# A change to a kernel

A Trainium2 kernel in raw Bass. Each change is traced through the code before it is run; then its result is given, and at the end why.

## The inputs

From the reference program:

~~~python
D_MODEL = 1024
BATCH = 1
SEQ = 256
DEPTH = 2
GRID_W = 64
HEAD_DIM = 64
QB = 128
N_BRANCH = 4
BRANCH_W = 256
A_HEADS = 4
A_KV_HEADS = 2
B_HEADS = 4
NA_ROWS = 8
NA_COLS = 16
C_HEADS = 4
C_KV_HEADS = 2
WINDOW = 128
D_HEADS = 4
MLA_Q_RANK = 192
MLA_KV_RANK = 128
MLA_NOPE = 64
MLA_ROPE = 32
MLA_V = 64
D_FF = 4 * D_MODEL
ROPE_THETA = 10000.0
EPS = 1e-6
IN_SPLITS = (
    A_HEADS * HEAD_DIM, A_KV_HEADS * HEAD_DIM, A_KV_HEADS * HEAD_DIM,
    B_HEADS * HEAD_DIM, B_HEADS * HEAD_DIM, B_HEADS * HEAD_DIM,
    C_HEADS * HEAD_DIM, C_KV_HEADS * HEAD_DIM, C_KV_HEADS * HEAD_DIM,
    MLA_Q_RANK, MLA_KV_RANK, MLA_ROPE,
)
IN_W = sum(IN_SPLITS)
kernel_name = "hybrid_gated_parallel_encoder"
_drawn_inputs = setup_inputs
def setup_inputs(seed: int = 0) -> dict:
    key = jax.random.key(seed)
    ks = jax.random.split(key, 24)
    def nrm(k, shape, scale):
        return jax.random.normal(k, shape, jnp.float32) * scale
    D = D_MODEL
    return {
        "x": nrm(ks[0], (BATCH, SEQ, D), 1.0),
        "norm1_g": 1.0 + nrm(ks[1], (DEPTH, D), 0.05),
        "w_in": nrm(ks[2], (DEPTH, D, IN_W), D ** -0.5),
        "w_gate": nrm(ks[3], (DEPTH, D, N_BRANCH * D), D ** -0.5),
        "b_gate": nrm(ks[4], (DEPTH, N_BRANCH * D), 0.1),
        "a_q_norm_g": 1.0 + nrm(ks[5], (DEPTH, HEAD_DIM), 0.05),
        "a_k_norm_g": 1.0 + nrm(ks[6], (DEPTH, HEAD_DIM), 0.05),
        "b_rel_bias": nrm(ks[7], (DEPTH, B_HEADS, 2 * NA_ROWS - 1, 2 * NA_COLS - 1), 0.5),
        "c_sink": nrm(ks[8], (DEPTH, C_HEADS), 0.5),
        "d_q_norm_g": 1.0 + nrm(ks[9], (DEPTH, MLA_Q_RANK), 0.05),
        "d_kv_norm_g": 1.0 + nrm(ks[10], (DEPTH, MLA_KV_RANK), 0.05),
        "d_w_uq": nrm(ks[11], (DEPTH, MLA_Q_RANK, D_HEADS * (MLA_NOPE + MLA_ROPE)), MLA_Q_RANK ** -0.5),
        "d_w_ukv": nrm(ks[12], (DEPTH, MLA_KV_RANK, D_HEADS * (MLA_NOPE + MLA_V)), MLA_KV_RANK ** -0.5),
        "w_branch": nrm(ks[13], (DEPTH, N_BRANCH, BRANCH_W, D), BRANCH_W ** -0.5),
        "w_o": nrm(ks[14], (DEPTH, D, D), D ** -0.5),
        "norm2_g": 1.0 + nrm(ks[15], (DEPTH, D), 0.05),
        "w_ff1": nrm(ks[16], (DEPTH, D, D_FF), D ** -0.5),
        "w_ff2": nrm(ks[17], (DEPTH, D_FF, D), D_FF ** -0.5),
        "final_g": 1.0 + nrm(ks[18], (D,), 0.05),
    }
def setup_inputs(seed=0):
    import zlib
    import numpy as np
    out = dict(_drawn_inputs(seed))
    spreads = {}
    factors = {'b_gate': 4.381,
     'a_q_norm_g': 8.0,
     'a_k_norm_g': 8.0,
     'c_sink': 8.0,
     'd_q_norm_g': 8.0,
     'd_kv_norm_g': 6.391}
    for name, (base, spread) in spreads.items():
        noise = np.random.default_rng([zlib.crc32(name.encode()), seed]).standard_normal(out[name].shape)
        drawn = base * np.exp(spread * noise) if base else spread * noise
        out[name] = __import__('jax').numpy.asarray(drawn.astype(out[name].dtype))
    for name, factor in factors.items():
        out[name] = (out[name] * factor).astype(out[name].dtype)
    return out
~~~

## The kernel

This version passes the check below. Parts that the changes do not touch are left out, as marked.

~~~python
from contextlib import ExitStack
import numpy as np
import concourse.bass as bass
from concourse import mybir
F32 = mybir.dt.float32
F32R = mybir.dt.float32r
ALU = mybir.AluOpType
ACT = mybir.ActivationFunctionType
AX = mybir.AxisListType.X
P = 128
D = 1024
SEQ = 256
T = SEQ // P
KD = D // P
DEPTH = 2
GRID_W = 64
ROWS = SEQ // GRID_W
HD = 64
H = 4
NB = 4
NA_ROWS, NA_COLS = 8, 16
BIAS_ROW = 2 * NA_COLS - 1
# ... lines 23 to 25 left out
QR, KVR, ROPE = 192, 128, 32
DQ = HD + ROPE
# ... lines 28 to 30 left out
AQ, AK, AV, BQ, BK, BV, CQ, CK, CV, DCQ, DCKV, DKR, IN_W = np.cumsum(
    [0, 256, 128, 128, 256, 256, 256, 256, 128, 128, QR, KVR, ROPE]).tolist()
IN_N = 8
IN_C = IN_W // IN_N
GATE_N = 4 * NB
# ... lines 36 to 48 left out
POS = {name: c for c, name in enumerate(CHUNKS)}
RAW, RING = 2, 4
AHEAD = 3
WMAX = KD * IN_C
assert NC % RING == 0 and NC % RAW == 0
MLP_LOOP = POS["f1", 1]
# ... lines 55 to 62 left out
HEADS = [(n, hh if n % 2 else (hh % 2) * 2 + hh // 2, hh // 2, hh % 2) for n in range(NB) for hh in range(H)]
# ... lines 64 to 81 left out
G1, G2, GQ, GKV = 0, KD, 2 * KD, 2 * KD + 2
NCOL = GKV + 1
VECTORS = {G1: KD, G2: KD, GQ: 1, GQ + 1: 1, GKV: 1}
C_ID = 0
# ... lines 86 to 88 left out
C_WIN = C_DIST + T * SEQ
C_N = C_WIN + GRID_W
# ... lines 91 to 101 stand in the diff
    tok = np.arange(SEQ)
    def rot(pos, half):
        inv = np.power(np.float32(10000.0), -np.arange(half, dtype=np.float32) / np.float32(half))
# ... lines 105 to 107 left out
    rc, rs = rot(tok // GRID_W, HD // 4)
# ... lines 109 to 114 left out
    kc = np.arange(GRID_W)[None, :]
# ... lines 116 to 123 left out
def trunk_kernel(nc, x, norm1_g, w_in, w_gate, b_gate, a_q_norm_g, a_k_norm_g, b_rel_bias, c_sink,
# ... lines 125 to 127 left out
    with ctx:
# ... lines 129 to 132 left out
        def sem(name):
            return ctx.enter_context(nc.semaphore(name))
        raw = sb("raw", [P, RAW, 2, WMAX // 2])
        w_hi = sb("w_hi", [P, RING, WMAX], F32R)
        w_lo = sb("w_lo", [P, RING, WMAX], F32R)
        xs = sb("xs", [P, T, D])
        act_hi = sb("act_hi", [P, KD, SEQ], F32R)
        act_lo = sb("act_lo", [P, KD, SEQ], F32R)
        qkv = sb("qkv", [P, T, IN_W])
# ... lines 142 to 167 left out
        vec_rows = sb("vec_rows", [DEPTH * NCOL, P])
        vec_all = sb("vec_all", [P, DEPTH * NCOL])
        gate_row = sb("gate_row", [P, 2, 512])
# ... lines 171 to 174 left out
        warm = sb("warm", [P, 1])
        mean = sb("mean", [P, NPC])
        rstd = sb("rstd", [P, T])
# ... lines 178 to 192 left out
        ident = cst[:, C_ID:C_ID + P]
# ... lines 194 to 199 left out
        bank_w = ps("bank_w", [P, 2, 512])
        bank_acc = ps("bank_acc", [P, 4, 512])
        bank_o = ps("bank_o", [P, 512])
        bank_x = ps("bank_x", [P, 512])
        first_u = [bank_w[:, 0, 0:SEQ], bank_o[:, 0:SEQ]]
        mix_banks = [bank_o[:, :], bank_x[:, :], bank_acc[:, 2, :], bank_acc[:, 3, :]]
        turn_banks = [bank_o[:, :], bank_x[:, :], bank_acc[:, 0, :], bank_acc[:, 1, :]]
        landed = [[sem(f"landed{r}_{h}") for h in range(2)] for r in range(RAW)]
# ... lines 208 to 217 stand in the diff
        half_ready = sem("half_ready")
        x_ready = sem("x_ready")
        mean_ready = sem("mean_ready")
        rstd_ready = sem("rstd_ready")
        h_ready = sem("h_ready")
        h_right_ready = sem("h_right_ready")
        root_row_ready = sem("root_row_ready")
        root_turned = sem("root_turned")
        h_turned = sem("h_turned")
        h_hi_ready = sem("h_hi_ready")
        h_lo_ready = sem("h_lo_ready")
        in_half = sem("in_half")
        in_act = sem("in_act")
        in_dve = sem("in_dve")
# ... lines 232 to 249 left out
        gate_read = sem("gate_read")
# ... lines 251 to 277 left out
        vec_ready = sem("vec_ready")
# ... lines 279 to 282 left out
        def vec(at, l):
            a = next(v for v, n in VECTORS.items() if v <= at < v + n)
            col = DEPTH * a + l * VECTORS[a] + at - a
            return vec_all[:, col:col + 1]
# ... lines 287 to 290 left out
        def in_bank(j, t, l):
            return j if l and j < 2 else t
        def split_view(buf, c):
            return buf[:, c % RING, 0:chunk_cols(c)]
        def gate_slot(n, q):
            return big[:, (4 * n + q) % 8, :]
        def loads_of_half(c):
            return 2 if CHUNKS[c][0] == "y" and CHUNKS[c][1] % 2 == 0 else 1
        def k_view(buf, c, k):
            return split_view(buf, c).rearrange("p (k n) -> p k n", k=k)
# ... lines 301 to 305 left out
        def landed_count(l, c, h, g=0):
            here = [16 * loads_of_half(b) for b in range(c % RAW, NC, RAW)]
            return l * sum(here) + 16 * (4 // RAW) * g + sum(here[:c // RAW + 1])
        def hi_count(l, c, h, g=0):
            return l * (2 * NC) + 8 * g + (2 * c + h + 1)
        def lo_count(l, c, g=0):
            return l * (2 * NC) + 8 * g + (2 * c + 2 + 2 * RAW)
        def used_count(l, c, g=0):
            return l * NC + 4 * g + (c + 1 + RING)
# ... lines 315 to 322 stand in the diff
                done = landed[c % RAW][h]
                dst = raw_half(c, h)
                if kind == "gate":
                    k = KD // 2 * (i % 2) + 2 * h
                    src = w_gate.rearrange("l (k p) (c n) -> l c p k n", p=P, n=512)[l, i // 2]
                    sp.dma_start(dst.rearrange("p (k n) -> p k n", k=2), src[:, k:k + 2, :]).then_inc(done, 16)
                elif kind in ("in", "f1"):
                    w, n = {"in": (w_in, IN_C), "f1": (w_ff1, 256)}[kind]
                    src = w.rearrange("l (k p) (c n) -> l c p k n", p=P, n=n)[bass.ds(l, 1), bass.ds(i + 2 * g, 1)]
                    src = src.rearrange("o a p k n -> (o a p) k n")[:, h * KD // 2:(h + 1) * KD // 2, :]
                    sp.dma_start(dst.rearrange("p (k n) -> p k n", k=KD // 2), src).then_inc(done, 16)
                elif kind == "y":
                    if i % 2:
                        src = w_branch.rearrange("l m (k p) n -> l m k p n", p=P)[:, i, h][bass.ds(l, 1)]
                        sp.dma_start(dst, src.rearrange("o p n -> (o p) n")).then_inc(done, 16)
                    else:
                        for b in range(2):
                            src = w_branch.rearrange("l m (b k p) n -> l m b k p n", b=2, k=2)[:, i, b, h][bass.ds(l, 1)]
                            sp.dma_start(dst[b * HD:(b + 1) * HD, :], src.rearrange("o p n -> (o p) n")).then_inc(done, 16)
                else:
                    w = {"o": w_o, "f2": w_ff2}[kind]
                    src = w.rearrange("l (c k p) n -> l c k p n", p=P, k=2)[:, :, h][bass.ds(l, 1), bass.ds(i + 2 * g, 1)]
                    sp.dma_start(dst, src.rearrange("o a p n -> (o a p) n")).then_inc(done, 16)
# ... lines 346 to 353 stand in the diff
                        load(c, l, g)
                for c in range(MLP_LOOP + 4 * MLP_TURNS, NC):
# ... lines 356 to 362 stand in the diff
        @block.gpsimd
        def _(pool):
# ... lines 365 to 376 left out
            pool.wait_ge(rows_clear, 1)
            for at, a, b in ((GQ, 0, P), (GQ + 1, P, QR)):
                pool.dma_start(vec_rows[DEPTH * at:DEPTH * (at + 1), 0:b - a], d_q_norm_g[:, a:b]).then_inc(d_rows_landed, 16)
# ... lines 380 to 385 left out
            def norm(k, l):
                for t in range(T):
# ... lines 388 to 393 left out
                    nc.gpsimd.tensor_tensor(rstd[:, t:t + 1], total, neg_half[:, 0:1], ALU.pow).then_inc(rstd_ready, 1)
            def gate_bias(l, g):
                row = b_gate[bass.ds(l, 1), g * 512:(g + 1) * 512]
                pool.dma_start(gate_row[:, g % 2, :], row.to_broadcast([P, 512])).then_inc(gate_row_landed[g % 2], 16)
            def bias_run(l, r):
                at = (NA_ROWS - 4 + r) * BIAS_ROW + NA_COLS - GRID_W
                tables = b_rel_bias[bass.ds(l, 1), 0]
                src = bass.AP(tensor=tables.tensor, offset=tables.offset + at,
                              ap=[[1, GRID_W], [(2 * NA_ROWS - 1) * BIAS_ROW, H], [1, RUN]])
# ... lines 403 to 411 stand in the diff
                    pool.dma_start(cst[:, C_ID + P:], table[:, C_ID + P:]).then_inc(cst_landed, 16)
                pool.dma_start(gain_qk[:, 0, :], a_q_norm_g[bass.ds(l, 1), :].to_broadcast([P, HD])).then_inc(gains_landed, 16)
                pool.dma_start(gain_qk[:, 1, :], a_k_norm_g[bass.ds(l, 1), :].to_broadcast([P, HD])).then_inc(gains_landed, 16)
                pool.dma_start(sink[:, :], c_sink[bass.ds(l, 1), :].to_broadcast([P, H])).then_inc(sink_landed, 16)
                pool.wait_ge(w_hi_ready, hi_count(l, 4, 1))
# ... lines 417 to 420 left out
                pool.wait_ge(w_hi_ready, hi_count(l, 5, 1))
                bias_run(l, 1)
                pool.wait_ge(sink_landed, l * 16 + 16)
                nc.gpsimd.tensor_tensor(nsink[:, :], sink[:, :], neg_one[:, :], ALU.mult).then_inc(nsink_ready, 1)
                pool.wait_ge(w_hi_ready, hi_count(l, 6, 1))
                pool.dma_start(w_uq[:, 0, :], uq[0:P, :]).then_inc(lat_landed, 16)
# ... lines 427 to 432 stand in the diff
                    blocks = bass.AP(tensor=run.tensor, offset=run[:, hd, :].offset,
                                     ap=[run.ap[0], [BIAS_ROW, SLOTS], [1, GRID_W]])
                    ins = nc.gpsimd.tensor_tensor(bias[:, hd, :, :], blocks,
                                                  window.unsqueeze(1).to_broadcast([P, SLOTS, GRID_W]), ALU.add)
# ... lines 437 to 440 left out
                for g in range(2, GROUPS):
                    pool.wait_ge(gate_read, l * GATE_N + 2 * (g - 1))
                    gate_bias(l, g)
                norm(2 * l + 1, l)
            pool.dma_start(scratch[:, 0:D], final_g.rearrange("(o d) -> o d", o=1).to_broadcast([P, D])).then_inc(final_g_landed, 16)
            norm(2 * DEPTH, DEPTH)
# ... lines 447 to 456 stand in the diff
                    return
                for h in range(2):
                    split_hi_half(c, h, l, g)
            def split_hi_half(c, h, l, g=0):
                act.wait_ge(w_used, l * NC + 4 * g + (c + 1))
                act.wait_ge(landed[c % RAW][h], landed_count(l, c, h, g))
                nc.scalar.activation(half_view(w_hi, c, h), raw_half(c, h),
                                     ACT.Copy).then_inc(w_hi_ready, 1)
# ... lines 465 to 494 stand in the diff
                    return
                act.wait_ge(x_turned, l * NX + (X_JOBS.index(name) + 1))
                x2 = bank_x[:, :].rearrange("p (b s) -> p b s", b=2)
                if name == "bq":
                    ins = nc.scalar.activation(qT[1].rearrange("p b (t s) -> p b t s", t=T), mirrored(x2), ACT.Copy)
                elif name in ("aq", "cq"):
                    ins = nc.scalar.activation(qT["abc".index(name[0])], x2, ACT.Copy)
                elif name == "bk":
                    ins = nc.scalar.activation(kT[1], x2, ACT.Copy)
# ... lines 504 to 509 stand in the diff
                elif name == "lkv":
                    ins = nc.scalar.activation(latT[:, 2, :], x2[:, 0, :], ACT.Copy, scale=vec(GKV, l))
                elif name in ("uq0", "uq1"):
# ... lines 513 to 515 left out
                    ins = nc.scalar.activation(qd[:, t, :, :].rearrange("p h d -> p (h d)"), bank_x[:, 0:H * DQ], ACT.Copy)
# ... lines 517 to 526 left out
            def exps(i, l):
                n, hd, _, _ = HEADS[i]
# ... lines 529 to 535 left out
                scale = (DQ if n == 3 else HD) ** -0.5
# ... lines 537 to 540 left out
            def normalise_second(i, l):
                b = i % 2
                act.wait_ge(rsum_ready, l * NH + (i + 1))
                nc.scalar.activation(prob[:, b, 1, :], prob[:, b, 1, :], ACT.Copy,
                                     scale=rsum[:, b, 1:2]).then_inc(prob_second_ready, 1)
# ... lines 546 to 552 left out
            def heads_hi(i, l):
                n, _, blk, half = HEADS[i]
# ... lines 555 to 559 left out
                dst, src = part_hi[:, n % 2, blk, :], bank_o[:, blk * SEQ:(blk + 1) * SEQ]
                if n == 1:
                    dst, src = dst.rearrange("p (t s) -> p t s", t=T), mirrored(src)
                nc.scalar.activation(dst, src, ACT.Copy).then_inc(o_hi_ready, 1)
            def gate(i, l):
                g, t = divmod(i, 2)
                z = gate_slot(g // 2, 2 * t + g % 2)
                act.wait_ge(gate_read, l * GATE_N + (i + 1))
                nc.scalar.activation(z, z, ACT.Tanh, scale=0.5).then_inc(gate_tanh, 1)
            def mix_hi(q, l):
                t, m = divmod(q, 2)
                kcs = slice(m * KD // 2, (m + 1) * KD // 2)
                act.wait_ge(mix_turned, l * 4 + (q + 1))
                nc.scalar.activation(act_hi[:, kcs, t * P:(t + 1) * P], mix_banks[q].rearrange("p (k s) -> p k s", s=P),
                                     ACT.Copy, scale=0.5).then_inc(mix_hi_ready, 1)
# ... lines 575 to 577 left out
                nc.scalar.activation(part_hi[:, b, :, :].rearrange("p k s -> p (k s)"), relu[b],
                                     ACT.Square).then_inc(u_hi_ready, 1)
            square_sum(0, 0)
# ... lines 581 to 603 stand in the diff
                    for i in pair_heads(HEAD_OUT, s):
                        heads_hi(i, l)
# ... lines 606 to 655 left out
            for t in range(T):
                act.wait_ge(rstd_ready, 2 * T * DEPTH + t + 1)
                act.wait_ge(gained, t + 1)
                nc.scalar.activation(h[:, t, 512:D], h[:, t, 512:D], ACT.Copy,
                                     scale=rstd[:, t:t + 1]).then_inc(h_right_ready, 1)
        @block.vector
        def _(dve):
            link = [0]
            def chained(ins, l):
                link[0] += 1
# ... lines 666 to 672 stand in the diff
                    return
                for hf in range(2):
                    split_lo_half(c, hf, l, g)
            def split_lo_half(c, hf, l, g=0):
# ... lines 677 to 688 stand in the diff
                    at, tok = (kc % 2) * SEQ + t * P, slice(t * P, (t + 1) * P)
# ... lines 690 to 700 stand in the diff
                if p == NPC - 1:
                    dve.wait_ge(w_used, used_count((k - 1) // 2, POS[last_chunk]))
                else:
                    dve.wait_ge(acc_done, (NPC - 1) * (k - 1) + p + 1)
                t, a, b = PIECES[p]
                bank = bank_acc[:, 2 * t + a // 512, a % 512:a % 512 + b - a]
                nc.vector.tensor_tensor(xs[:, t, a:b], xs[:, t, a:b], bank, ALU.add).then_inc(x_ready, 1)
            qk_a = scratch[:, 0:T * 384].rearrange("p (t c) -> p t c", t=T)
            rot_a = scratch[:, T * 384:2 * T * 384].rearrange("p (t c) -> p t c", t=T)
            def a_squares(l):
                dve.wait_ge(in_act, l * IN_N + 2)
                dve.wait_ge(in_dve, l * IN_N + 2)
                chained(nc.vector.tensor_tensor(qk_a, qkv[:, :, AQ:AV], qkv[:, :, AQ:AV], ALU.mult), l)
                nc.vector.tensor_reduce(ss_a[:, :, :].rearrange("p t h -> p (t h)"),
                                        qk_a.rearrange("p t (h d) -> p (t h) d", d=HD), AX, ALU.add).then_inc(ss_a_ready, 1)
            def a_norm(l):
# ... lines 717 to 719 left out
                for t in range(T):
                    src, dst = (v[:, t, :].rearrange("p (h d) -> p h d", d=HD) for v in (qkv[:, :, AQ:AV], qk_a))
                    for a, b, step, to in ((0, 4, 2, 0), (1, 4, 2, 2), (4, 6, 1, 4)):
                        scale = rs_a[:, t, a:b:step]
# ... lines 724 to 817 left out
            def normalise(i, l):
                n, _, _, _ = HEADS[i]
# ... lines 820 to 829 left out
            def heads_lo(i, l):
                n, _, blk, half = HEADS[i]
# ... lines 832 to 834 left out
                dst, src = part_lo[:, n % 2, blk, :], bank_o[:, blk * SEQ:(blk + 1) * SEQ]
                hi = f32(part_hi[:, n % 2, blk, :])
                if n == 1:
                    dst, src, hi = dst.rearrange("p (t s) -> p t s", t=T), mirrored(src), hi.rearrange("p (t s) -> p t s", t=T)
                nc.vector.tensor_tensor(dst, src, hi, ALU.subtract).then_inc(o_lo_ready, 1)
            def mix_lo(q, l):
                t, m = divmod(q, 2)
                dve.wait_ge(mix_hi_ready, l * 4 + (q + 1))
                hi, lo = (a[:, m * KD // 2:(m + 1) * KD // 2, t * P:(t + 1) * P] for a in (act_hi, act_lo))
                nc.vector.scalar_tensor_tensor(out=lo, in0=mix_banks[q].rearrange("p (k s) -> p k s", s=P), scalar=0.5,
                                               in1=f32(hi), op0=ALU.mult, op1=ALU.subtract).then_inc(mix_lo_ready, 1)
            def gate_add(i, l):
                g, t = divmod(i, 2)
                if t == 0:
                    dve.wait_ge(gate_row_landed[g % 2], 16 * (l * GROUPS // 2 + g // 2 + 1))
# ... lines 850 to 857 stand in the diff
                    if q < 3:
                        dve.wait_ge(y_done, l * 12 + (3 * n + q + 1))
                    else:
                        dve.wait_ge(w_used, used_count(l, POS["y", n]))
                    y = bank_w[:, W_AT["y", n, q] % 2, :]
                    g = gate_slot(n, q)
                    if n == 0:
                        nc.vector.scalar_tensor_tensor(out=mix[:, q, :], in0=g, scalar=1.0, in1=y, op0=ALU.add,
                                                       op1=ALU.mult).then_inc(y_read, 1)
                        continue
                    k = 4 * (n - 1) + q
                    nc.vector.scalar_tensor_tensor(out=tmp[:, k % 2, :], in0=g, scalar=1.0, in1=y, op0=ALU.add,
                                                   op1=ALU.mult).then_inc(y_read, 1)
                    dve.wait_ge(y_read, l * 16 + (k + 5))
                    nc.vector.tensor_tensor(mix[:, q, :], mix[:, q, :], tmp[:, k % 2, :], ALU.add).then_inc(mixed, 1)
            def mlp(i, l, g=0):
                b = i % 2
                dve.wait_ge(w_used, used_count(l, POS["f1", i], g))
# ... lines 876 to 880 left out
                else:
                    ins = nc.vector.scalar_tensor_tensor(out=relu[b].rearrange("p (d s) -> p d s", d=2),
                                                         in0=bank_w[:, b, :].rearrange("p (d s) -> p d s", d=2), scalar=0.0,
                                                         in1=root_row[:, :].unsqueeze(1).to_broadcast([P, 2, SEQ]),
                                                         op0=ALU.max, op1=ALU.mult)
                ins.then_inc(relu_ready, 1)
                dve.wait_ge(relu_ready, l * FF_N + 2 * g + (i + 1))
                nc.vector.tensor_tensor(sq[b], relu[b], relu[b], ALU.mult).then_inc(u_squared, 1)
                dve.wait_ge(u_squared, l * FF_N + 2 * g + (i + 1))
                dve.wait_ge(u_hi_ready, l * FF_N + 2 * g + (i + 1))
# ... lines 891 to 907 stand in the diff
                    if s == 2:
                        a_squares(l)
# ... lines 910 to 921 left out
                        heads_lo(i, l)
                    if kind == "y" and j < NB - 1:
# ... lines 924 to 933 stand in the diff
                        a_rotate(l)
                    if kind != "y":
                        for c in SPLIT_AT[s]:
                            split_lo(c, l)
# ... lines 938 to 970 left out
                with dve.Fori(0, MLP_TURNS) as g:
                    for i in (1, 2):
                        split_lo(POS["f1", i] + AHEAD - 1, l, g)
                        mlp(i, l, g)
                        split_lo(POS["f2", i - 1] + AHEAD - 1, l, g)
                split_lo(POS["f2", FF_N - 1], l)
                mlp(FF_N - 1, l)
                k, last = 2 * l + 2, ("f2", FF_N - 1)
                if l + 1 < DEPTH:
                    split_lo(0, l + 1)
# ... lines 981 to 992 stand in the diff
                dve.wait_ge(x_ready, added_count(k, p))
                half = slice(m * 512, (m + 1) * 512)
                return nc.vector.tensor_tensor(h[:, t, half], xs[:, t, half], scratch[:, half], ALU.mult)
            def scale_gained(t):
                dve.wait_ge(rstd_ready, 2 * T * DEPTH + t + 1)
                dve.wait_ge(gained, t + 1)
                nc.vector.tensor_scalar(h[:, t, 0:512], h[:, t, 0:512], rstd[:, t:t + 1], None, ALU.mult).then_inc(h_ready, 1)
# ... lines 1000 to 1011 left out
        def _(pe):
# ... lines 1013 to 1017 left out
            def split_product(dst, sides, start, stop, lo_counts=None):
                for k, (s_hi, s_lo, m_hi, m_lo) in enumerate(sides):
                    if lo_counts is not None:
                        pe.wait_ge(h_lo_ready, lo_counts[k])
# ... lines 1022 to 1024 left out
                    ins = nc.tensor.matmul(dst, s_lo, m_hi, start=False, stop=last)
                return ins
            def turn(src, t, k, kcs):
                for kc in kcs:
                    if k and t and kc % 2 == 0:
                        pe.wait_ge(h_lo_ready, k * 2 * KD + (kc + 2))
                    at = (kc % 2) * SEQ + t * P
# ... lines 1032 to 1042 stand in the diff
                turn(xs, t, k, range(a // P, b // P))
            def small(step, l):
                name = X_STEP.get(step)
# ... lines 1046 to 1053 left out
                if name == "bq":
                    pe.wait_ge(in_act, l * IN_N + -(-BV // IN_C))
                    pe.wait_ge(in_dve, l * IN_N + -(-BV // IN_C))
                if name == "ck":
                    pe.wait_ge(in_act, l * IN_N + IN_N)
# ... lines 1059 to 1067 left out
                if name in ("aq", "bq", "bk", "cq"):
                    src = {"aq": qkv[:, :, AQ:AK], "bq": qkv[:, :, BQ:BK], "bk": qkv[:, :, BK:BV], "cq": cq_order}[name]
# ... lines 1070 to 1094 left out
            def scores(j, l):
# ... lines 1096 to 1100 left out
                for t in range(T):
                    keys = slice(t * SEQ, (t + 1) * SEQ)
                    for half in range(2):
                        if n == 3:
                            q, k = qT[3][0:DQ, 2 * blk + half, :], kT[3][0:DQ, 2 * blk + half, :]
                        else:
                            rows = slice(half * HD, (half + 1) * HD)
# ... lines 1108 to 1111 left out
            def turn_prob(i, l):
# ... lines 1113 to 1117 left out
                for kt in range(T):
                    for t in range(T):
                        at = kt * SEQ + t * P
                        ins = nc.tensor.transpose(bank_acc[:, 2 + b, at:at + P], prob[:, b, t, kt * P:(kt + 1) * P], ident)
                ins.then_inc(prob_turned, 1)
            def values(j, l):
                n, _, blk, _ = HEADS[2 * j]
# ... lines 1125 to 1139 left out
            def project(j, t, l, kcs=range(KD), lo_counts=None):
                hi, lo = k_view(w_hi, j, KD), k_view(w_lo, j, KD)
                tok = slice(t * P, (t + 1) * P)
                sides = [(act_hi[:, kc, tok], act_lo[:, kc, tok], hi[:, kc, :], lo[:, kc, :]) for kc in kcs]
# ... lines 1144 to 1154 stand in the diff
                    pe.wait_ge(w_lo_ready, 2 + hf + 1 + 2 * RAW)
                    project(1, 0, 0, kcs)
                pe.wait_ge(in_dve, 1)
                project(1, 1, 0)
            def project_next_layer(l):
                left, right = range(0, KD // 2), range(KD // 2, KD)
# ... lines 1161 to 1169 stand in the diff
                pe.wait_ge(in_act, l * IN_N + 2)
                project(1, 1, l)
            def project_both(j, l):
                pe.wait_ge(w_lo_ready, lo_count(l, j))
                pe.wait_ge(in_act, l * IN_N + j)
                if j == 2:
                    pe.wait_ge(in_dve, l * IN_N + 1)
                project(j, 0, l)
                pe.wait_ge(in_dve, l * IN_N + j)
                project(j, 1, l)
            def bank_free(job, l):
                k = W_AT[job]
                if k < 2:
                    pe.wait_ge((in_act, in_dve)[k], l * IN_N + IN_N)
# ... lines 1184 to 1189 left out
            def feature_block(dst, c, d, kcs=range(KD), lo_counts=None):
                hi, lo = k_view(w_hi, c, KD), k_view(w_lo, c, KD)
# ... lines 1192 to 1197 left out
            def gate(i, l):
                g, t = divmod(i, 2)
                tok = slice(t * P, (t + 1) * P)
                bank_free(("gate", g, t), l)
                for half in range(2):
                    c = POS["gate", 2 * g + half]
                    hi, lo = k_view(w_hi, c, KD // 2), k_view(w_lo, c, KD // 2)
# ... lines 1205 to 1237 left out
            def token_sum(c, a_hi, a_lo, p, start, stop, ks=(0, 1)):
                hi, lo = k_view(w_hi, c, 2), k_view(w_lo, c, 2)
                t, a, b = p
                tok, dst = slice(t * P, (t + 1) * P), bank_acc[:, 2 * t + a // 512, a % 512:a % 512 + b - a]
# ... lines 1242 to 1264 left out
            def mlp_out(i, l, g=0):
# ... lines 1266 to 1271 left out
                ins.then_inc(w_used, 1)
            def mlp_out_last(l):
                a, b = FF_N - 2, FF_N - 1
                def part(i, p, ks=(0, 1)):
                    return token_sum(POS["f2", i], part_hi[:, i % 2], part_lo[:, i % 2], PIECES[p], False,
                                     i == b and ks[-1] == 1, ks)
                pe.wait_ge(w_lo_ready, lo_count(l, POS["f2", a]))
                pe.wait_ge(u_lo_ready, l * FF_N + (a + 1))
                part(a, 0)
                part(a, 1)
                pe.wait_ge(w_lo_ready, lo_count(l, POS["f2", b]))
                pe.wait_ge(u_lo_ready, l * FF_N + (b + 1))
# ... lines 1284 to 1297 stand in the diff
                                     c == 0, c == 3)
                k = 2 * l + 1
                for c in range(4):
                    pe.wait_ge(mix_lo_ready, l * 4 + (c // 2 + 1))
                    pe.wait_ge(w_lo_ready, lo_count(l, POS["o", c]))
# ... lines 1303 to 1311 left out
                part(0, 3).then_inc(w_used, 1)
                turn_x(k, 0)
                turn_x(k, 1)
                for c in range(1, 4):
                    ins = part(c, 2)
                ins.then_inc(acc_done, 1)
                part(1, 3).then_inc(w_used, 1)
# ... lines 1319 to 1335 stand in the diff
                    kind, j = CHUNKS[s]
                    small((s, 0), l)
# ... lines 1338 to 1377 left out
~~~

## The check

Each version is built for the chip and then run in the instruction-level simulator with its race detector on. The run must end, and the outputs must be finite and agree with the reference within bounds. A version can fail by a data race, a semaphore race, a deadlock, NaN or inf, wrong values, a read of memory that it has not written, or a refusal by the build. The simulator fills memory that was never written with NaN and refuses most reads of bytes that still belong to an earlier tile.

## Change 1, to the kernel above

~~~diff
--- before.py
+++ after.py
@@ -91,11 +91,12 @@
 NK = 2 * DEPTH + 1
 PIECES = [(0, 0, 512), (0, 512, D), (1, 0, 512), (1, 512, D)]
 NPC = len(PIECES)
-PIECE_OF_FIRST = [(0, 0, D), (1, 0, D)]
+PIECES_OF_FIRST = [(0, 0, 512), (1, 0, 512), (0, 512, D), (1, 512, D)]
 def pieces(k):
-    return PIECES if k else PIECE_OF_FIRST
+    return PIECES if k else PIECES_OF_FIRST
 def summed_count(k, p):
     return sum(len(pieces(j)) for j in range(k)) + p + 1
+FIRST_TURNED = [3, 4, 7, 8]
 def added_count(k, p):
     return NPC * (k - 1) + p + 1
 def constants():
@@ -208,10 +209,11 @@
         w_hi_ready = sem("w_hi_ready")
         w_lo_ready = sem("w_lo_ready")
         w_used = sem("w_used")
-        x_landed = [sem(f"x_landed{t}") for t in range(T)]
+        x_landed = [[sem(f"x_landed{t}_{m}") for m in range(2)] for t in range(T)]
         ident_landed = sem("ident_landed")
         cst_landed = sem("cst_landed")
         rows_landed = sem("rows_landed")
+        later_rows_landed = sem("later_rows_landed")
         d_rows_landed = sem("d_rows_landed")
         rows_clear = sem("rows_clear")
         rows_turned = sem("rows_turned")
@@ -315,8 +317,10 @@
         block = ctx.enter_context(nc.Block())
         @block.sync
         def _(sp):
-            for t in range(T):
-                sp.dma_start(xs[:, t, :], x[0, t * P:(t + 1) * P, :]).then_inc(x_landed[t], 16)
+            def load_x(m):
+                half = slice(m * 512, (m + 1) * 512)
+                for t in range(T):
+                    sp.dma_start(xs[:, t, half], x[0, t * P:(t + 1) * P, half]).then_inc(x_landed[t][m], 16)
             def load_half(c, h, l, g=0):
                 sp.wait_ge(w_lo_ready, l * (2 * NC) + 8 * g + (2 * c + h + 1))
                 kind, i = CHUNKS[c]
@@ -346,8 +350,11 @@
             def load(c, l, g=0):
                 for h in range(2):
                     load_half(c, h, l, g)
+            for m in range(2):
+                load_x(m)
+                load_half(0, m, 0)
             for l in range(DEPTH):
-                for c in range(MLP_LOOP):
+                for c in range(0 if l else 1, MLP_LOOP):
                     load(c, l)
                 with sp.Fori(0, MLP_TURNS) as g:
                     for c in range(MLP_LOOP, MLP_LOOP + 4):
@@ -356,7 +363,7 @@
                     load(c, l)
             for t in range(T):
                 for m, ready in enumerate((h_ready, h_right_ready)):
-                    sp.wait_ge(ready, T * DEPTH + t + 1)
+                    sp.wait_ge(ready, t + 1)
                     half = slice(m * 512, (m + 1) * 512)
                     sp.dma_start(out[0, t * P:(t + 1) * P, half], h[:, t, half]).then_inc(stored, 16)
             sp.wait_ge(stored, 16 * T * 2)
@@ -403,9 +410,6 @@
                 pool.dma_start(run[r * GRID_W:(r + 1) * GRID_W, :, :], src).then_inc(bias_landed, 16)
             for l in range(DEPTH):
                 norm(2 * l, l)
-                pool.wait_ge(gate_read, l * GATE_N)
-                for g in range(2):
-                    gate_bias(l, g)
                 uq = d_w_uq[bass.ds(l, 1)].rearrange("o k n -> (o k) n")
                 pool.wait_ge(w_hi_ready, hi_count(l, 3, 1))
                 if l == 0:
@@ -427,6 +431,9 @@
                 pool.dma_start(w_uq[0:QR - P, 1, :], uq[P:QR, :]).then_inc(lat_landed, 16)
                 pool.wait_ge(w_hi_ready, hi_count(l, 7, 1))
                 pool.dma_start(w_ukv[:, :], d_w_ukv[bass.ds(l, 1)].rearrange("o k n -> (o k) n")).then_inc(lat_landed, 16)
+                pool.wait_ge(gate_read, l * GATE_N)
+                for g in range(2):
+                    gate_bias(l, g)
                 pool.wait_ge(cst_landed, 16)
                 pool.wait_ge(bias_landed, l * 32 + 32)
                 for hd in range(H):
@@ -447,10 +454,10 @@
         @block.scalar
         def _(act):
             act.dma_start(ident, table[:, C_ID:C_ID + P]).then_inc(ident_landed, 16)
+            for v, at, landed_rows in ((norm1_g, G1, rows_landed), (norm2_g, G2, later_rows_landed)):
+                rows = vec_rows[DEPTH * at:DEPTH * (at + KD), :]
+                act.dma_start(rows, v.rearrange("l (k p) -> (l k) p", p=P)).then_inc(landed_rows, 16)
             act.wait_ge(rows_clear, 1)
-            for v, at, n in ((norm1_g, G1, KD), (norm2_g, G2, KD)):
-                rows = vec_rows[DEPTH * at:DEPTH * (at + n), :]
-                act.dma_start(rows, v.rearrange("l (k p) -> (l k) p", p=P)).then_inc(rows_landed, 16)
             nc.scalar.activation(warm[:, :], warm[:, :], ACT.Exp)
             def split_hi(c, l, g=0):
                 if c >= NC:
@@ -465,30 +472,28 @@
             def square_sum(k, p):
                 t, a, b = pieces(k)[p]
                 if k == 0:
-                    act.wait_ge(x_landed[t], 16)
+                    act.wait_ge(x_landed[t][a // 512], 16)
                 else:
                     act.wait_ge(x_ready, added_count(k, p))
                 nc.scalar.activation(qkv[:, t, a:b], xs[:, t, a:b], ACT.Square, scale=float(D) ** -0.5,
                                      accum_out=mean[:, p:p + 1]).then_inc(mean_ready, 1)
-            def scale_right(k, t):
-                act.wait_ge(rstd_ready, k * T + (t + 1))
-                nc.scalar.activation(h[:, t, 512:D], xs[:, t, 512:D], ACT.Copy,
-                                     scale=rstd[:, t:t + 1]).then_inc(h_right_ready, 1)
             def turned_hi(k, gain, l, t, kcs):
                 for kc in kcs:
                     act.wait_ge(h_turned, k * 8 + t * 4 + (kc // 2 + 1))
                     at = (kc % 2) * SEQ + t * P
                     nc.scalar.activation(act_hi[:, kc, t * P:(t + 1) * P], turn_banks[kc // 2][:, at:at + P], ACT.Copy,
                                          scale=vec(gain + kc, l)).then_inc(h_hi_ready, 1)
-            def turned_hi_both(k, gain, l, kcs):
+            def turned_hi_first(kcs):
                 for kc in kcs:
-                    act.wait_ge(h_turned, k * 8 + 4 + (kc // 2 + 1))
+                    act.wait_ge(h_turned, FIRST_TURNED[kc // 2])
                     src = turn_banks[kc // 2][:, (kc % 2) * SEQ:(kc % 2 + 1) * SEQ]
-                    nc.scalar.activation(act_hi[:, kc, :], src, ACT.Copy, scale=vec(gain + kc, l)).then_inc(h_hi_ready, 2)
+                    nc.scalar.activation(act_hi[:, kc, :], src, ACT.Copy, scale=vec(G1 + kc, 0)).then_inc(h_hi_ready, 2)
             def in_evac(j, l):
                 act.wait_ge(in_half, l * IN_N + (j + 1))
+                if j == 0:
+                    act.wait_ge(rstd_ready, 2 * l * T + 1)
                 nc.scalar.activation(qkv[:, 0, j * IN_C:(j + 1) * IN_C], bank_w[:, in_bank(j, 0, l), 0:IN_C],
-                                     ACT.Copy).then_inc(in_act, 1)
+                                     ACT.Copy, scale=rstd[:, 0:1]).then_inc(in_act, 1)
             def evac(step, l):
                 name = X_STEP.get(step)
                 if name is None:
@@ -504,6 +509,7 @@
                 elif name in ("ak", "ck"):
                     ins = nc.scalar.activation(kT["abc".index(name[0])][:, 0, :], x2[:, 0, :], ACT.Copy)
                 elif name == "lq":
+                    act.wait_ge(vec_ready, 2)
                     nc.scalar.activation(latT[:, 0, :], x2[:, 0, :], ACT.Copy, scale=vec(GQ, l))
                     ins = nc.scalar.activation(latT[0:QR - P, 1, :], x2[0:QR - P, 1, :], ACT.Copy,
                                                scale=vec(GQ + 1, l)[0:QR - P, :])
@@ -581,23 +587,26 @@
             square_sum(0, 1)
             split_hi_half(0, 0, 0)
             act.wait_ge(vec_ready, 1)
-            turned_hi_both(0, G1, 0, range(0, KD // 2))
+            turned_hi_first(range(0, 6))
             split_hi_half(0, 1, 0)
-            turned_hi_both(0, G1, 0, range(KD // 2, KD))
-            split_hi(1, 0)
+            turned_hi_first(range(6, KD))
+            split_hi_half(1, 0, 0)
+            square_sum(0, 2)
             in_evac(0, 0)
+            split_hi_half(1, 1, 0)
+            square_sum(0, 3)
             split_hi(2, 0)
             for l in range(DEPTH):
                 if l:
+                    turned_hi(2 * l, G1, l, 0, range(0, KD // 2))
                     square_sum(2 * l, 0)
+                    turned_hi(2 * l, G1, l, 0, range(KD // 2, KD))
                     square_sum(2 * l, 1)
-                    scale_right(2 * l, 0)
-                    turned_hi(2 * l, G1, l, 0, range(KD))
+                    in_evac(0, l)
+                    turned_hi(2 * l, G1, l, 1, range(0, KD // 2))
                     square_sum(2 * l, 2)
+                    turned_hi(2 * l, G1, l, 1, range(KD // 2, KD))
                     square_sum(2 * l, 3)
-                    in_evac(0, l)
-                    scale_right(2 * l, 1)
-                    turned_hi(2 * l, G1, l, 1, range(KD))
                     split_hi(2, l)
                 for s in range(STEPS):
                     kind, j = CHUNKS[s]
@@ -666,7 +675,7 @@
                 ins.then_inc(dve_link, 1)
                 dve.wait_ge(dve_link, link[0])
             nc.vector.memset(warm[:, :], 0.0)
-            nc.vector.memset(vec_rows[:, :], 0.0).then_inc(rows_clear, 1)
+            nc.vector.memset(vec_rows[DEPTH * GQ:DEPTH * NCOL, :], 0.0).then_inc(rows_clear, 1)
             dve.sem_inc(w_lo_ready, 2 * RAW)
             def split_lo(c, l, g=0):
                 if c >= NC:
@@ -677,12 +686,6 @@
                 dve.wait_ge(w_hi_ready, hi_count(l, c, hf, g))
                 nc.vector.tensor_tensor(half_view(w_lo, c, hf), raw_half(c, hf),
                                         f32(half_view(w_hi, c, hf)), ALU.subtract).then_inc(w_lo_ready, 1)
-            def scaled(k, t, m):
-                dve.wait_ge(rstd_ready, k * T + (t + 1))
-                half = slice(m * 512, (m + 1) * 512)
-                return nc.vector.tensor_scalar(h[:, t, half], xs[:, t, half], rstd[:, t:t + 1], None, ALU.mult)
-            def scale_left(k, t):
-                scaled(k, t, 0).then_inc(h_ready, 1)
             def turned_lo(k, gain, l, t, kcs):
                 for kc in kcs:
                     dve.wait_ge(h_hi_ready, k * 2 * KD + t * KD + (kc // 2 * 2 + 2))
@@ -690,11 +693,11 @@
                     nc.vector.scalar_tensor_tensor(out=act_lo[:, kc, tok], in0=turn_banks[kc // 2][:, at:at + P],
                                                    scalar=vec(gain + kc, l), in1=f32(act_hi[:, kc, tok]), op0=ALU.mult,
                                                    op1=ALU.subtract).then_inc(h_lo_ready, 1)
-            def turned_lo_both(k, gain, l, kcs):
+            def turned_lo_first(kcs):
                 for kc in kcs:
-                    dve.wait_ge(h_hi_ready, k * 2 * KD + 2 * (kc // 2 * 2 + 2))
+                    dve.wait_ge(h_hi_ready, 2 * (kc // 2 * 2 + 2))
                     src = turn_banks[kc // 2][:, (kc % 2) * SEQ:(kc % 2 + 1) * SEQ]
-                    nc.vector.scalar_tensor_tensor(out=act_lo[:, kc, :], in0=src, scalar=vec(gain + kc, l),
+                    nc.vector.scalar_tensor_tensor(out=act_lo[:, kc, :], in0=src, scalar=vec(G1 + kc, 0),
                                                    in1=f32(act_hi[:, kc, :]), op0=ALU.mult,
                                                    op1=ALU.subtract).then_inc(h_lo_ready, 2)
             def residual(k, p, last_chunk):
@@ -850,8 +853,9 @@
                     dve.wait_ge(gate_first, l * GROUPS + (g + 1))
                 else:
                     dve.wait_ge(w_used, used_count(l, POS["gate", i]))
-                nc.vector.tensor_tensor(gate_slot(g // 2, 2 * t + g % 2), bank_w[:, t, :], gate_row[:, g % 2, :],
-                                        ALU.add).then_inc(gate_read, 1)
+                nc.vector.scalar_tensor_tensor(out=gate_slot(g // 2, 2 * t + g % 2), in0=bank_w[:, t, :],
+                                               scalar=rstd[:, t:t + 1], in1=gate_row[:, g % 2, :], op0=ALU.mult,
+                                               op1=ALU.add).then_inc(gate_read, 1)
             def branch(n, l, quarters):
                 for q in quarters:
                     dve.wait_ge(gate_tanh, l * GATE_N + (4 * n + 2 * (q % 2) + q // 2 + 1))
@@ -891,17 +895,17 @@
                 nc.vector.tensor_tensor(part_lo[:, b, :, :].rearrange("p k s -> p (k s)"), sq[b],
                                         f32(part_hi[:, b, :, :].rearrange("p k s -> p (k s)")),
                                         ALU.subtract).then_inc(u_lo_ready, 1)
-            for t in range(T):
-                scaled(0, t, 0).then_inc(h_ready, 1)
-                scaled(0, t, 1).then_inc(h_right_ready, 1)
-            dve.wait_ge(rows_turned, 1)
-            nc.vector.tensor_copy(vec_all[:, :], bank_acc[:, 2, 0:DEPTH * NCOL]).then_inc(vec_ready, 1)
+            def gains(n, a, b):
+                dve.wait_ge(rows_turned, n)
+                nc.vector.tensor_copy(vec_all[:, a:b], bank_acc[:, 2, a:b]).then_inc(vec_ready, 1)
+            gains(1, 0, DEPTH * KD)
             dve.wait_ge(vec_ready, 1)
             split_lo_half(0, 0, 0)
-            turned_lo_both(0, G1, 0, range(0, KD // 2))
+            turned_lo_first(range(0, 6))
             split_lo_half(0, 1, 0)
-            turned_lo_both(0, G1, 0, range(KD // 2, KD))
-            split_lo(1, 0)
+            turned_lo_first(range(6, KD))
+            split_lo_half(1, 0, 0)
+            split_lo_half(1, 1, 0)
             for l in range(DEPTH):
                 for s in range(STEPS):
                     kind, j = CHUNKS[s]
@@ -924,10 +928,13 @@
                         branch(j, l, (3,))
                     if kind == "in":
                         dve.wait_ge(w_used, used_count(l, j))
-                        nc.vector.tensor_copy(qkv[:, 1, j * IN_C:(j + 1) * IN_C],
-                                              bank_w[:, in_bank(j, 1, l), 0:IN_C]).then_inc(in_dve, 1)
+                        if j == 0:
+                            dve.wait_ge(rstd_ready, 2 * l * T + 2)
+                        nc.vector.tensor_scalar(qkv[:, 1, j * IN_C:(j + 1) * IN_C], bank_w[:, in_bank(j, 1, l), 0:IN_C],
+                                                rstd[:, 1:2], None, ALU.mult).then_inc(in_dve, 1)
                     if s == 0 and l == 0:
                         split_lo(2, 0)
+                        gains(2, DEPTH * KD, DEPTH * NCOL)
                     if s == 3:
                         a_norm(l)
                     if s == 4:
@@ -981,12 +988,10 @@
                     split_lo(1, l + 1)
                     residual(k, 0, last)
                     residual(k, 1, last)
-                    scale_left(k, 0)
+                    turned_lo(k, G1, l + 1, 0, range(0, KD // 2))
                     residual(k, 2, last)
-                    turned_lo(k, G1, l + 1, 0, range(0, KD // 2))
+                    turned_lo(k, G1, l + 1, 0, range(KD // 2, KD))
                     residual(k, 3, last)
-                    turned_lo(k, G1, l + 1, 0, range(KD // 2, KD))
-                    scale_left(k, 1)
                     turned_lo(k, G1, l + 1, 1, range(KD))
                     split_lo(2, l + 1)
             def with_gain(t, m, p):
@@ -1032,11 +1037,9 @@
                     ins = nc.tensor.transpose(turn_banks[kc // 2][:, at:at + P], src[:, t, kc * P:(kc + 1) * P], ident)
                     if kc % 2:
                         ins.then_inc(h_turned, 1)
-            def turn_h(l, t):
-                pe.wait_ge(h_ready, l * T + (t + 1))
-                turn(h, t, 2 * l, range(0, KD // 2))
-                pe.wait_ge(h_right_ready, l * T + (t + 1))
-                turn(h, t, 2 * l, range(KD // 2, KD))
+            def turn_first(t, m):
+                pe.wait_ge(x_landed[t][m], 16)
+                turn(xs, t, 0, range(m * KD // 2, (m + 1) * KD // 2))
             def turn_x(k, p):
                 t, a, b = PIECES[p]
                 pe.wait_ge(x_ready, added_count(k, p))
@@ -1144,11 +1147,25 @@
                 ins = split_product(bank_w[:, in_bank(j, t, l), 0:IN_C], sides, kcs[0] == 0, kcs[-1] == KD - 1, lo_counts)
                 if kcs[-1] == KD - 1:
                     ins.then_inc(w_used if t == T - 1 else in_half, 1)
+            def project_high_parts_first(kcs):
+                hi, lo, tok = k_view(w_hi, 0, KD), k_view(w_lo, 0, KD), slice(0, P)
+                dst = bank_w[:, in_bank(0, 0, 0), 0:IN_C]
+                pe.wait_ge(w_hi_ready, kcs[0] // (KD // 2) + 1)
+                for kc in kcs:
+                    pe.wait_ge(h_hi_ready, 2 * (kc + 1))
+                    nc.tensor.matmul(dst, act_hi[:, kc, tok], hi[:, kc, :], start=kc == 0, stop=False)
+                pe.wait_ge(w_lo_ready, kcs[0] // (KD // 2) + 1 + 2 * RAW)
+                for kc in kcs:
+                    nc.tensor.matmul(dst, act_hi[:, kc, tok], lo[:, kc, :], start=False, stop=False)
+                for kc in kcs:
+                    pe.wait_ge(h_lo_ready, 2 * (kc + 1))
+                    ins = nc.tensor.matmul(dst, act_lo[:, kc, tok], hi[:, kc, :], start=False, stop=kc == KD - 1)
+                if kcs[-1] == KD - 1:
+                    ins.then_inc(in_half, 1)
             def project_first_layer():
                 left, right = range(0, KD // 2), range(KD // 2, KD)
                 for hf, kcs in enumerate((left, right)):
-                    pe.wait_ge(w_lo_ready, hf + 1 + 2 * RAW)
-                    project(0, 0, 0, kcs, [2 * (kc + 1) for kc in kcs])
+                    project_high_parts_first(kcs)
                     project(0, 1, 0, kcs)
                 pe.wait_ge(in_act, 1)
                 for hf, kcs in enumerate((left, right)):
@@ -1161,9 +1178,10 @@
                 base = 2 * l * 2 * KD
                 pe.wait_ge(w_lo_ready, lo_count(l, 0))
                 project(0, 0, l, lo_counts=[base + kc + 1 for kc in range(KD)])
+                turn_x(2 * l, 2)
                 pe.wait_ge(w_lo_ready, lo_count(l, 1))
                 project(1, 0, l, left)
-                turn_h(l, 1)
+                turn_x(2 * l, 3)
                 project(1, 0, l, right)
                 pe.wait_ge(in_act, l * IN_N + 1)
                 project(0, 1, l, lo_counts=[base + KD + kc + 1 for kc in range(KD)])
@@ -1284,14 +1302,13 @@
                 part(b, 0).then_inc(acc_done, 1)
                 part(b, 1).then_inc(acc_done, 1)
                 part(a, 2)
+                if l + 1 < DEPTH:
+                    turn_x(2 * l + 2, 0)
                 part(a, 3).then_inc(w_used, 1)
+                if l + 1 < DEPTH:
+                    turn_x(2 * l + 2, 1)
                 part(b, 2).then_inc(acc_done, 1)
-                if l + 1 < DEPTH:
-                    part(b, 3, (0,))
-                    turn_h(l + 1, 0)
-                    part(b, 3, (1,)).then_inc(w_used, 1)
-                else:
-                    part(b, 3).then_inc(w_used, 1)
+                part(b, 3).then_inc(w_used, 1)
             def w_o_sums(l):
                 def part(c, p):
                     return token_sum(POS["o", c], act_hi[:, 2 * c:2 * c + 2], act_lo[:, 2 * c:2 * c + 2], PIECES[p],
@@ -1319,17 +1336,23 @@
                 turn_x(k, 2)
                 for c in range(2, 4):
                     part(c, 3).then_inc(w_used, 1)
+            def turn_rows(n):
+                nc.tensor.transpose(bank_acc[:, 2, 0:n], vec_rows[0:n, :], ident[0:n, 0:n]).then_inc(rows_turned, 1)
             keep_warm(5)
-            turn_h(0, 0)
-            pe.wait_ge(rows_landed, 16 * 2)
-            pe.wait_ge(d_rows_landed, 16 * 3)
-            nc.tensor.transpose(bank_acc[:, 2, 0:DEPTH * NCOL], vec_rows[:, :],
-                                ident[0:DEPTH * NCOL, 0:DEPTH * NCOL]).then_inc(rows_turned, 1)
-            turn_h(0, 1)
+            for t in range(T):
+                turn_first(t, 0)
+            pe.wait_ge(rows_landed, 16)
+            turn_rows(DEPTH * KD)
+            for t in range(T):
+                turn_first(t, 1)
             keep_warm(2)
             for l in range(DEPTH):
                 if l == 0:
                     project_first_layer()
+                    pe.wait_ge(later_rows_landed, 16)
+                    pe.wait_ge(d_rows_landed, 16 * 3)
+                    pe.wait_ge(vec_ready, 1)
+                    turn_rows(DEPTH * NCOL)
                 else:
                     project_next_layer(l)
                 for s in range(2, STEPS):
~~~

### Trace

1. Hunks in order.
 - Pieces: layer 0 goes from 2 pieces to 4, ordered (t0 left, t1 left, t0 right, t1 right). `FIRST_TURNED` is new.
 - Semaphores: `x_landed[t][m]`, `later_rows_landed`.
 - SP: x arrives in halves, interleaved with the halves of chunk 0. The store waits become `t + 1`.
 - Pool: `gate_bias` for g=0,1 moves after the `w_ukv` load.
 - ACT: row DMAs move before `rows_clear`. `scale_right` goes. `turned_hi_first` is new, `in_evac` scales by `rstd[:, 0:1]`, `lq` waits `vec_ready` 2, and the prologue and layer starts are reordered.
 - DVE: the memset covers rows 32..37 only. `scaled` goes. `gate_add` and the `in` evacuation multiply by `rstd`. `gains` runs in two parts, and the next-layer tail is reordered.
 - PE: `turn_first`, `project_high_parts_first`, `turn_x` in place of `turn_h`, `turn_rows` twice.

2. Algebra. The old operand was x·rstd·gain and the new one is x·gain, with rstd a per-token factor. Tokens lie on partitions of the `in` and gate outputs, so a [P,1] scalar is the right shape. Printed matmul consumers of this act_hi are `project` and `project_high_parts_first` (evacuated by ACT for t=0, DVE for t=1) and `gate`, and all now scale. The bias is added after scaling: `op0=ALU.mult, op1=ALU.add`. Values agree.

3. Vector rows. DEPTH*KD=16 and DEPTH*GQ=32; NCOL=19 gives 38 rows. norm1 fills rows 0..15 and norm2 rows 16..31, both whole. The memset starts at partition 32, and the d rows still wait `rows_clear`. `turn_rows(16)` reads rows 0..15 after `rows_landed` 16. `turn_rows(38)` waits `later_rows_landed` 16, `d_rows_landed` 48 and `vec_ready` 1, so bank_acc[2] is rewritten only after the first copy has read it. `gains(2, 16, 38)` then copies the rest. No row is read unwritten.

4. Who reads the late gains? ACT reads GQ in `lq` behind `vec_ready` 2. The `lkv` position in X_JOBS is left out; the printed branch order places `lq` first. G2 is used after attention, long after. Can a later PE write to bank_acc[2] meet the DVE read of `gains(2)`? `turn_prob` needs probabilities that descend from DVE's `in_dve` increments issued after `gains(2)`. Closed for the printed users.

5. Can `gains(2)` deadlock? DVE at s=0 finishes the chunk 0 evacuation (`in_dve` 1), runs `split_lo(2, 0)`, then waits `rows_turned` 2. PE needs `in_act` 1, the low halves of chunk 1 (done before the loop) and `in_dve` 1. All precede that wait.

6. Layer 0 turns. The pair increments of `h_turned` are: t0 left 1,2; t1 left 3,4; t0 right 5,6; t1 right 7,8. A whole bank (both tokens) is complete at 3, 4, 7, 8, exactly `FIRST_TURNED`. PE has left the bank before ACT reads it. DVE waits h_hi 4, 8, 12, 16, so it reads after ACT has finished both kc of that bank. No PSUM collision on these banks. `keep_warm`'s target is left out, but its place at the end of the turns is unchanged.

7. `project_high_parts_first`. Left: w_hi 1, h_hi 2,4,6,8, w_lo 1+4=5, then h_lo 2,4,6,8. Right: w_hi 2, h_hi 10..16, w_lo 6, h_lo 10..16. ACT makes kc 0..5 before `split_hi_half(0, 1, 0)`, and PE's left half needs only kc 0..3. Bank 0 starts at kc 0 with its first matmul and stops at kc 7 with its last; `project(0, 1, ...)` uses bank 1, as `in_bank` gives t for l=0. The three products match `split_product`. `in_half` rises once, at the right half.

8. SP at start. `load_half(0, 0, 0)` needs w_lo_ready 1 and the second half 2; DVE's `sem_inc(w_lo_ready, 2 * RAW)` gives 4. The l=0 loop starts at 1, so chunk 0 is not loaded twice and the landed counts hold.

9. Does ACT block on rstd? Before `in_evac(0, 0)` it has issued pieces 0, 1, 2. Token 0 needs pieces 0 and 2, count 3. Piece 3 follows `in_evac`. Norm lines 388 to 393 are left out: they must choose the columns by token from `pieces(k)` and wait `summed_count(0, 2)=3`. Contiguous columns, or a branch on `k`, would fail here. The printed helpers `pieces` and `summed_count` take k and suggest the general form; this stays open.

10. Junk writes of `square_sum` into qkv. Piece 2 writes qkv[:,0,512:1024] and piece 3 qkv[:,1,512:1024]. With IN_W=2144, IN_C=268, `in_evac(0, 0)` writes 0:268 of t=0 after rstd 1. DVE writes t=1 only after `rstd_ready` 2·l·T+2, which follows all of token 1's squares. Those writes are ordered through mean_ready and rstd_ready. In layer 1 token 0 needs pieces 0 and 1, both before `in_evac`, and token 1's pieces 2 and 3 precede rstd 2lT+2.

11. Is rstd still norm1's when gates read it? Pool's `norm(2l+1)` follows ACT's sums, which follow `x_ready` residuals, which follow w_o and so every `gate_add`. Closed through `mean_ready`. The DVE wait at j==0 covers both columns for later chunks and gates.

12. Layer boundary, k=2. PE: b0, b1 (acc_done), a2, `turn_x(2, 0)` on x_ready 5, a3, `turn_x(2, 1)` on 6, b2, b3. DVE: residuals 0, 1, then turned_lo left, residual 2, turned_lo right, residual 3. `turn_x(2, 1)` writes bank_acc 0 and 1, which residuals 0 and 1 read; x_ready 6 follows both. Left goes to bank_o and bank_x. ACT: left copies (h_turned 17,18), piece 0, right copies (19,20), piece 1, `in_evac`. DVE's residual 2 needs acc_done from b2, behind `turn_x(2, 1)`, which needs only residual 1. No cycle.

13. Continuing, `project(0, 0, 1)` needs h_lo 33..40, given before residual 3. `turn_x(2, 2)` waits x_ready 7 and `turn`'s h_lo 34, 36; `turn_x(2, 3)` waits 8 and h_lo 38, 40. Thus token 1 enters a bank only after ACT and DVE finished token 0 there. PE then waits in_act 9, reachable since ACT has pieces 0 and 1 issued and pool is already at `norm(2, 1)`. ACT's token 1 copies follow. act_hi is overwritten only after h_turned increments issued behind the last f1 matmuls; the Trainium skill's TensorE page states that matmuls complete in program order.

14. xs readers. PE and ACT wait `x_landed` directly; DVE's residual reaches it through mean and rstd. Final h: only `scale_gained` and the last ACT loop still increment `h_ready` and `h_right_ready`, so `t + 1` matches.

15. Pool move: gate_row slots wait gate_read l·16 and the landed counts are unchanged. Before that, within the layer, pool waits for the square sums, w_hi up to chunk 7 and the earlier loads and `in` work, not for a gate of that layer. No cycle.

16. Operand rules. `gate_add` has one PSUM tensor (`in0`), an SBUF [P,1] scalar and an SBUF `in1`. The PSUM and Vector pages of the Trainium skill permit one PSUM tensor input. The ACT scale pointer from SBUF is likewise legal.

17. Weighing: no printed line fails. The riskiest new access is the reuse of bank_acc[0:2] by `turn_x(2, 1)`, closed by `pe.wait_ge(x_ready, added_count(k, p))`. The residual doubt is the unseen `norm` body with interleaved pieces. The forecast is a pass.

Verdict before the run: it passes the check (chance of passing: 84 in 100).

### Result

The version passed the check. It also gave the right result on a Trainium2 chip.

## Why change 1 passed

A near version failed with a data race:

~~~text
RaceCondition: Single-core race (core 0)
READ(warm) without proper synchronization with prior op WRITE(warm) which is DVE instruction #1, but this READ is only synchronized with DVE instructions through #0.
Prior Instruction I-1969 : DVE Memset out=[dt.float32@warm_set:[[1, 128], [1, 1]]] mode=Const constant=0 
Current Instruction I-713 : ACT Activation out=[dt.float32@warm_set:[[1, 128], [1, 1]]] in=[dt.float32@warm_set:[[1, 128], [1, 1]], 0, 1, 0] func=ActivationFunctionType.Exp 
~~~

From that version to this one:

~~~diff
--- before.py
+++ after.py
@@ -458,4 +458,5 @@
                 rows = vec_rows[DEPTH * at:DEPTH * (at + KD), :]
                 act.dma_start(rows, v.rearrange("l (k p) -> (l k) p", p=P)).then_inc(landed_rows, 16)
+            act.wait_ge(rows_clear, 1)
             nc.scalar.activation(warm[:, :], warm[:, :], ACT.Exp)
             def split_hi(c, l, g=0):
~~~

The easiest place to break is the wait `act.wait_ge(rows_clear, 1)`. After the change the row DMAs stand before it. The memset behind it covers only `vec_rows[DEPTH * GQ:DEPTH * NCOL, :]`, rows 32 to 37, while those DMAs write rows 0 to 31. For the rows, ACT no longer needs the wait.

It still orders another buffer. DVE issues `nc.vector.memset(warm[:, :], 0.0)` and then the row memset that increments `rows_clear`. ACT next runs `nc.scalar.activation(warm[:, :], warm[:, :], ACT.Exp)`. The near version lacks the wait, and the checker names that pair: I-713 reads `warm`, written by I-1969, DVE instruction #1, while synchronized only through #0.

The rule is in the message: a cross-engine read must be synchronized through the instruction that wrote the bytes. The increment sits on the later memset, yet covers the earlier one. The Trainium skill's PSUM page calls the VectorE queue strict FIFO, and the simulator accepted the order.

The other risks close through `FIRST_TURNED`, the `x_ready` and `h_lo_ready` waits around the reused banks, and `pe.wait_ge(vec_ready, 1)` before the second `turn_rows`. The near version on a chip: not run.

The trace in hindsight. Steps 6, 7, 12 and 13 carried the pass: bank completion at 3, 4, 7, 8, and `x_ready` 5 to 8 at the layer boundary recount correctly. The trace is incomplete, though: step 3 treats `rows_clear` only as the guard of the d rows, and no step asks what orders ACT's read of `warm`, the place the near version broke. Step 9 rested on the left-out `norm` body with the interleaved pieces. Step 4 rested on the left-out `X_JOBS` order for `vec_ready`. The passing run settles both for the simulator, and the right result on the chip agrees.

To carry over. When a change moves DMAs ahead of a wait and shrinks the memset that signals it, list every buffer written earlier on the signalling engine and read after the wait, since the wait may still order one of those.
